# A change to a kernel

A Trainium2 kernel in Tile. Each change is traced through the code before it is run; then its result is given, and at the end why.

## The inputs

From the reference program:

~~~python
D_MODEL = 1024
BATCH = 1
SEQ = 1024
DEPTH = 1
CTX_LEN = 256
GRID_W = 64
HG_HEADS = 4
HG_DK = 128
HG_DV = 128
HG_WIDTH = HG_HEADS * HG_DK
HG_CHUNK = 64
RG_WIDTH = 512
RG_BLOCKS = 8
RG_BLOCK = RG_WIDTH // RG_BLOCKS
RG_CONV = 4
RG_C = 8.0
MIX_WIDTH = HG_WIDTH + RG_WIDTH
IN_COLS = 5 * HG_WIDTH + 2 * RG_WIDTH
D_FF = -(-8 * D_MODEL // (3 * 256)) * 256
N_MOD = 6
EPS = 1e-6
kernel_name = 'hybrid_hgrn2_rglru_prefix_dit_block'
_drawn_inputs = setup_inputs
def setup_inputs(seed: int = 0) -> dict:
    key = jax.random.key(seed)
    ks = jax.random.split(key, 24)
    def nrm(k, shape, scale):
        return scale * jax.random.normal(k, shape, jnp.float32)
    a0 = jax.random.uniform(ks[16], (DEPTH, 2, RG_WIDTH), jnp.float32, 0.9, 0.999)
    s = a0 ** (1.0 / RG_C)
    return {
        'x': nrm(ks[0], (BATCH, SEQ, D_MODEL), 1.0),
        'c': nrm(ks[1], (BATCH, D_MODEL), 1.0),
        'ctx': nrm(ks[2], (BATCH, CTX_LEN, D_MODEL), 1.0),
        'c_ctx': nrm(ks[3], (D_MODEL,), 1.0),
        'w_mod': nrm(ks[4], (DEPTH, D_MODEL, N_MOD * D_MODEL), 0.5 * D_MODEL ** -0.5),
        'b_mod': nrm(ks[5], (DEPTH, N_MOD * D_MODEL), 0.02),
        'norm_g': 1.0 + nrm(ks[6], (DEPTH, 4, D_MODEL), 0.02),
        'w_in': nrm(ks[7], (DEPTH, D_MODEL, IN_COLS), D_MODEL ** -0.5),
        'hg_lb_logits': nrm(ks[8], (DEPTH, 2, HG_WIDTH), 1.0),
        'hg_gnorm': 1.0 + nrm(ks[9], (DEPTH, HG_DV), 0.02),
        'rg_conv_w': nrm(ks[10], (DEPTH, RG_CONV, RG_WIDTH), RG_CONV ** -0.5),
        'rg_conv_b': nrm(ks[11], (DEPTH, RG_WIDTH), 0.02),
        'rg_w_a': nrm(ks[12], (DEPTH, 2, RG_BLOCKS, RG_BLOCK, RG_BLOCK), RG_BLOCK ** -0.5),
        'rg_b_a': nrm(ks[13], (DEPTH, 2, RG_WIDTH), 0.02),
        'rg_w_x': nrm(ks[14], (DEPTH, 2, RG_BLOCKS, RG_BLOCK, RG_BLOCK), RG_BLOCK ** -0.5),
        'rg_b_x': nrm(ks[15], (DEPTH, 2, RG_WIDTH), 0.02),
        'rg_lambda': jnp.log(s) - jnp.log1p(-s),
        'w_out': nrm(ks[17], (DEPTH, MIX_WIDTH, D_MODEL), MIX_WIDTH ** -0.5),
        'w_ffn_gate': nrm(ks[18], (DEPTH, D_MODEL, D_FF), D_MODEL ** -0.5),
        'w_ffn_up': nrm(ks[19], (DEPTH, D_MODEL, D_FF), D_MODEL ** -0.5),
        'w_ffn_down': nrm(ks[20], (DEPTH, D_FF, D_MODEL), D_FF ** -0.5),
    }
def setup_inputs(seed=0):
    import zlib
    import numpy as np
    out = dict(_drawn_inputs(seed))
    spreads = {}
    factors = {'ctx': 3.455,
     'norm_g': 4.122,
     'hg_gnorm': 76.477,
     'rg_b_a': 105.462,
     'rg_b_x': 92.507,
     'rg_conv_b': 8.404,
     'c_ctx': 3.589}
    for name, (base, spread) in spreads.items():
        noise = np.random.default_rng([zlib.crc32(name.encode()), seed]).standard_normal(out[name].shape)
        drawn = base * np.exp(spread * noise) if base else spread * noise
        out[name] = jnp.asarray(drawn.astype(out[name].dtype))
    for name, factor in factors.items():
        out[name] = (out[name] * factor).astype(out[name].dtype)
    return out
~~~

## The kernel

This version passes the check below.

~~~python
from contextlib import ExitStack
import numpy as np
import concourse.bass as bass
import concourse.tile as tile
from concourse import mybir
from concourse._compat import with_exitstack
F32 = mybir.dt.float32
F32R = mybir.dt.float32r
U8 = mybir.dt.uint8
AF = mybir.ActivationFunctionType
ALU = mybir.AluOpType
PSUM = bass.MemoryType.PSUM
DRAM = bass.MemoryType.DRAM
P = 128
D = 1024
KD = D // P
SEQ = 1024
CTX = 256
T = SEQ + CTX
HW_ = 512
NH = 4
FF = 2816
KF = FF // P
EPS = 1e-6
NR = 77
LEVELS = (1, 2, 4, 8, 16, 32)
def level_masks():
    s = np.arange(P)[:, None]
    t = np.arange(P)[None, :]
    out = [s == t]
    for m in LEVELS:
        out.append((s // (2 * m) == t // (2 * m)) & (s // m != t // m))
    return np.concatenate([x.astype(np.float32) for x in out], axis=1)
def view(base, off, dims):
    return bass.AP(base.tensor, base.offset + off, [base.ap[0], *dims])
@with_exitstack
def block_kernel(ctx: ExitStack, tc: tile.TileContext, x, c, cx, c_ctx, w_mod, b_mod, norm_g, w_in, lb_logits, gnorm,
                 conv_w, conv_b, w_a, b_a, w_x, b_x, lam, w_out, w_g, w_u, w_d, identity, masks, out):
    nc = tc.nc
    V, S, G, PE, SP = nc.vector, nc.scalar, nc.gpsimd, nc.tensor, nc.sync
    const = ctx.enter_context(tc.tile_pool(name="const", bufs=1))
    dram = ctx.enter_context(tc.tile_pool(name="dram", bufs=1, space=DRAM))
    psm = ctx.enter_context(tc.tile_pool(name="psm", bufs=4, space=PSUM))
    psx = ctx.enter_context(tc.tile_pool(name="psx", bufs=4, space=PSUM))
    sm = ctx.enter_context(tc.tile_pool(name="sm", bufs=4))
    def ps_mm():
        return psm.tile([P, 512], F32, tag="mm", name="mm")
    def ps_x():
        return psx.tile([P, 512], F32, tag="px", name="px")
    OMG = ((0, 4), (4, 7), (7, 8))
    om_d = [[dram.tile([e - a, P, 512], F32, name=f"om_d{a}{b}") for b in range(2)] for a, e in OMG]
    g_d = [[dram.tile([P, 512], F32, name=f"g_d{n}_{j}") for j in range(KF // 2)] for n in range(7)]
    mod_d = [dram.tile([1, D], F32, name=f"mod_d{j}") for j in range(4)]
    x1_d = [dram.tile([P, D], F32, name=f"x1_d{i}") for i in range(8)]
    ident = const.tile([P, P], F32, name="ident")
    SP.dma_start(ident, identity)
    setup = ExitStack()
    tmp0 = setup.enter_context(tc.tile_pool(name="tmp0", bufs=1, side="right"))
    rowc = tmp0.tile([16, P], F32, name="rowc")
    SP.dma_start(rowc[0:8], c)
    SP.dma_start(rowc[8:16], c_ctx)
    rows = tmp0.tile([NR, P], F32, name="rows")
    r0 = 0
    offs, small = {}, []
    for name, src, n in (("lb", lb_logits, 8), ("cw", conv_w, 16), ("cb", conv_b, 4), ("ba", b_a, 8), ("bx", b_x, 8), ("lam", lam, 8),
                         ("gn", gnorm, 1), ("bm", b_mod[0:16], 16), ("g0", norm_g[0:8], 8)):
        small.append((rows[r0:r0 + n], src))
        offs[name] = r0
        r0 += n
    mask = const.tile([P, 7, P], U8, name="mask")
    neg_half = const.tile([P, 8], F32, name="neg_half")
    V.memset(neg_half, -0.5)
    ones = const.tile([P, 1], F32, name="ones")
    V.memset(ones, 1.0)
    zeros = const.tile([P, 1], F32, name="zeros")
    V.memset(zeros, 0.0)
    pt = ps_x()
    PE.transpose(pt[:, :16], rowc, ident[:16, :16])
    cc = const.tile([P, 16], F32, name="cc")
    cs = const.tile([P, 16], F32, name="cs")
    V.tensor_copy(cc, pt[:, :16])
    S.activation(cs, pt[:, :16], AF.Sigmoid)
    c2 = const.tile([P, KD, 2], F32, name="c2")
    V.tensor_mul(c2, cs.rearrange("p (v k) -> p k v", v=2), cc.rearrange("p (v k) -> p k v", v=2))
    c4 = const.tile([P, KD, 4], F32R, name="c4")
    S.activation(c4[:, :, 0:2], c2, AF.Copy)
    V.tensor_sub(c4[:, :, 2:4], c2, c4[:, :, 0:2].bitcast(F32))
    cols = const.tile([P, NR], F32, name="cols")
    def col(name, j, n=1):
        return cols[:, offs[name] + j:offs[name] + j + n]
    def view1(ap, j):
        return ap[8 * j:8 * j + 8].rearrange("(o a) p -> o (a p)", o=1)
    def rstd_from(sumsq, n, width):
        ms = sm.tile([P, 4], F32, tag="ms", name="ms")
        V.tensor_scalar(ms[:, :width], sumsq, 1.0 / n, EPS, op0=ALU.mult, op1=ALU.add)
        rs = sm.tile([P, 4], F32, tag="rs", name="rs")
        G.tensor_tensor(rs[:, :width], ms[:, :width], neg_half[:, :width], op=ALU.pow)
        return rs
    def split(hi, lo, src):
        S.activation(hi, src, AF.Copy)
        V.tensor_sub(lo, src, hi.bitcast(F32))
    def mm3(ps, lh, ll, rh, rl, first, last):
        PE.matmul(ps, lh, rh, start=first, stop=False)
        PE.matmul(ps, lh, rl, start=False, stop=False)
        PE.matmul(ps, ll, rh, start=False, stop=last)
    def pool(name, side="left"):
        return tc.tile_pool(name=name, bufs=1, side=side, reuse_waits="tile")
    ph1 = ExitStack()
    hpool = ph1.enter_context(pool("hpool"))
    wpool = ph1.enter_context(pool("wpool"))
    BL = ((0, 512), (512, 512), (1024, 256))
    hh = [hpool.tile([P, KD, n], F32R, name=f"hh{b}") for b, (_, n) in enumerate(BL)]
    hl = [hpool.tile([P, KD, n], F32R, name=f"hl{b}") for b, (_, n) in enumerate(BL)]
    prepped = {}
    def prep_w(c0):
        raw = wpool.tile([P, KD, P], F32, tag="raw", name="raw", bufs=2)
        SP.dma_start(raw, w_in[:, c0:c0 + P].rearrange("(k p) f -> p k f", p=P))
        hi = wpool.tile([P, KD, P], F32R, tag="whi", name="whi", bufs=2)
        lo = wpool.tile([P, KD, P], F32R, tag="wlo", name="wlo", bufs=2)
        split(hi, lo, raw)
        prepped[c0] = hi, lo
    def inproj(c0, blocks, evac):
        if c0 not in prepped:
            prep_w(c0)
        hi, lo = prepped.pop(c0)
        for b in blocks:
            n = BL[b][1]
            ps = ps_mm()
            for k in range(KD):
                mm3(ps[:, :n], hi[:, k, :], lo[:, k, :], hh[b][:, k, :], hl[b][:, k, :], k == 0, k == KD - 1)
            evac(b, ps[:, :n])
    with pool("st") as st:
        xt = {}
        def load_x(b):
            for i in range(4 * b, 4 * b + (4 if b < 2 else 2)):
                xt[i] = st.tile([P, D], F32, tag="xt", name="xt", bufs=6)
                SP.dma_start(xt[i], x[i * P:(i + 1) * P, :] if i < 8 else cx[(i - 8) * P:(i - 7) * P, :])
        def norm_x(b):
            for i in range(4 * b, 4 * b + (4 if b < 2 else 2)):
                ss = sm.tile([P, 1], F32, tag="ss", name="ss")
                jk = st.tile([P, D], F32, tag="jk", name="jk")
                S.activation(jk, xt[i], AF.Square, accum_out=ss)
                rs = rstd_from(ss, D, 1)
                V.tensor_scalar_mul(xt[i], xt[i], rs[:, 0:1])
        def turn(b, k):
            pt = ps_x()
            n = BL[b][1]
            for i in range(n // P):
                PE.transpose(pt[:, i * P:(i + 1) * P], xt[4 * b + i][:, k * P:(k + 1) * P], ident)
            return pt[:, :n]
        pm = [ps_mm() for _ in range(4)]
        wms = []
        def load_wm(k):
            wms.append(st.tile([P, 2, D], F32, tag="wm", name="wm", bufs=3))
            for n in range(2):
                SP.dma_start(wms[k][:, n, :], w_mod[k * P:(k + 1) * P, n * D:(n + 1) * D])
        with tc.manual_schedule(engines={nc.sync.engine}):
            load_wm(0)
            load_wm(1)
            load_x(0)
            for k in range(2, KD):
                load_wm(k)
                for dst, src in small[2 * k - 4:2 * k - 2]:
                    SP.dma_start(dst, src)
            prep_w(0)
            load_x(1)
            prep_w(HW_)
            load_x(2)
            mk = st.tile([P, 7 * P], F32, name="mk")
            SP.dma_start(mk, masks)
        for k in range(KD):
            for n in range(4):
                wh = st.tile([P, 512], F32R, tag="wmh", name="wmh", bufs=3)
                wl = st.tile([P, 512], F32R, tag="wml", name="wml", bufs=3)
                split(wh, wl, wms[k][:, n // 2, n % 2 * 512:(n % 2 + 1) * 512])
                for i, w in enumerate((wh, wl)):
                    PE.matmul(pm[n][:4, :], c4[:, k, :], w, start=(k == 0 and i == 0), stop=(k == KD - 1 and i == 1))
        norm_x(0)
        xa = st.tile([P, KD, 512], F32, name="xa")
        for k in range(KD):
            S.activation(xa[:, k, :], turn(0, k), AF.Copy)
        pt = ps_x()
        PE.transpose(pt[:, :NR], rows, ident[:NR, :NR])
        V.tensor_copy(cols, pt[:, :NR])
        la = const.tile([P, 8], F32, name="la")
        lg = const.tile([P, 8], F32, name="lg")
        ls = const.tile([P, 8], F32, name="ls")
        ls2 = const.tile([P, 8], F32, name="ls2")
        lp = const.tile([P, 8], F32, name="lp")
        S.activation(la, col("lam", 0, 8), AF.Abs)
        S.activation(lg, la, AF.Sigmoid, scale=-1.0)
        V.tensor_scalar(ls, lg, -1.0, 2.0, op0=ALU.mult, op1=ALU.add)
        V.reciprocal(ls, ls)
        V.tensor_mul(ls, ls, lg)
        V.tensor_mul(ls2, ls, ls)
        V.tensor_scalar_mul(lp, ls2, 1.0 / 17.0)
        for n in (15, 13, 11, 9, 7, 5, 3):
            V.scalar_tensor_tensor(lp, lp, 1.0 / n, ls2, op0=ALU.add, op1=ALU.mult)
        V.scalar_tensor_tensor(lp, lp, 1.0, ls, op0=ALU.add, op1=ALU.mult)
        V.tensor_scalar_min(la, col("lam", 0, 8), 0.0)
        V.scalar_tensor_tensor(la, lp, -2.0, la, op0=ALU.mult, op1=ALU.add)
        loga = const.tile([P, 8], F32, name="loga")
        nloga = const.tile([P, 8], F32, name="nloga")
        V.tensor_scalar_mul(loga, la, 8.0)
        V.tensor_scalar_mul(nloga, la, -8.0)
        lbe = const.tile([P, 8], F32, name="lbe")
        lbr = const.tile([P, 8], F32, name="lbr")
        lb = const.tile([P, 8], F32, name="lb")
        omlb = const.tile([P, 8], F32, name="omlb")
        V.tensor_sub(lbe, col("lb", 0, 8), col("lb", 0, 8))
        S.activation(lbe, lbe, AF.Exp)
        V.reciprocal(lbr, lbe)
        V.tensor_mul(lbe, lbe, lbr)
        V.tensor_sub(lb, lbe, lbe)
        V.tensor_scalar(omlb, lb, -1.0, 1.0, op0=ALU.mult, op1=ALU.add)
        mrow = st.tile([4, 2 * D], F32, name="mrow")
        for n in range(4):
            if n % 2:
                V.tensor_copy(mrow[:, n * 512:(n + 1) * 512], pm[n][:4, :])
            else:
                S.activation(mrow[:, n * 512:(n + 1) * 512], pm[n][:4, :], AF.Copy)
        pt = ps_x()
        for j in range(16):
            PE.transpose(pt[:, 4 * j:4 * j + 4], mrow[:, j * P:(j + 1) * P], ident[0:4, 0:4])
        mcol = st.tile([P, 16, 2], F32, name="mcol")
        ptv = pt[:, 0:64].rearrange("p (j h v) -> p j h v", h=2, v=2)
        V.tensor_copy(mcol, ptv[:, :, 1, :])
        V.tensor_add(mcol, mcol, ptv[:, :, 0, :])
        V.tensor_add(mcol, mcol, col("bm", 0, 16).unsqueeze(2).to_broadcast([P, 16, 2]))
        V.scalar_tensor_tensor(mcol[:, 8:16, :], mcol[:, 8:16, :], 1.0, col("g0", 0, 8).unsqueeze(2).to_broadcast([P, 8, 2]),
                               op0=ALU.add, op1=ALU.mult)
        for b in range(3):
            n = BL[b][1]
            v = b // 2
            if b:
                norm_x(b)
            for k in range(KD):
                src = turn(b, k) if b else xa[:, k, :]
                hf = st.tile([P, 512], F32, tag="hf", name="hf", bufs=3)
                S.activation(hh[b][:, k, :], src, AF.Identity, bias=mcol[:, k, v:v + 1], scale=mcol[:, 8 + k, v:v + 1])
                V.tensor_scalar(hf[:, :n], src, mcol[:, 8 + k, v:v + 1], mcol[:, k, v:v + 1], op0=ALU.mult, op1=ALU.add)
                V.tensor_sub(hl[b][:, k, :], hf[:, :n], hh[b][:, k, :].bitcast(F32))
        V.tensor_copy(mask.rearrange("p a b -> p (a b)"), mk)
    setup.close()
    cur = [None]
    def slot(tag, shape, bufs):
        return cur[0].tile(shape, F32, tag=tag, name=tag, bufs=bufs)
    def mod_rows():
        for j in range(4):
            for n in range(2):
                acc = slot("acc", [P, 512], 1)
                c0 = (2 + j) * D + n * 512
                for k in range(KD):
                    rw = ogp.tile([P, 4, P], F32, tag="on", name="on", bufs=2).rearrange("p a b -> p (a b)")
                    SP.dma_start(rw, w_mod[k * P:(k + 1) * P, c0:c0 + 512])
                    if k == 0:
                        V.tensor_scalar_mul(acc, rw, c2[:, k, 0:1])
                    else:
                        V.scalar_tensor_tensor(acc, rw, c2[:, k, 0:1], acc, op0=ALU.mult, op1=ALU.add)
                    yield
                yield
                ps = ps_x()
                PE.matmul(ps[0:1, :], ones, acc, start=True, stop=True)
                br, gr = (slot("kt", [P, 4, P], 2).rearrange("p a b -> p (a b)") for _ in range(2))
                SP.dma_start(br[0:1, :], view1(b_mod, 2 + j)[:, n * 512:(n + 1) * 512])
                V.tensor_add(br[0:1, :], br[0:1, :], ps[0:1, :])
                if j != 1:
                    SP.dma_start(gr[0:1, :], view1(norm_g, {0: 1, 2: 2, 3: 3}[j])[:, n * 512:(n + 1) * 512])
                    V.scalar_tensor_tensor(br[0:1, :], br[0:1, :], 1.0 if j == 2 else 0.0, gr[0:1, :], op0=ALU.add, op1=ALU.mult)
                SP.dma_start(mod_d[j][:, n * 512:(n + 1) * 512], br[0:1, :])
    steps = mod_rows()
    def mod_steps(n):
        for _ in range(n):
            next(steps, None)
    def rg_gates():
        bd = slot("bd", [P, 4, 4, P], 1)
        G.memset(bd, 0.0)
        for d in range(2):
            for w, src in ((0, w_a), (1, w_x)):
                for e in range(2):
                    SP.dma_start(bd[e * 64:(e + 1) * 64, :, 2 * d + w, e * 64:(e + 1) * 64],
                                 src[d].rearrange("(t e) i j -> e i t j", e=2)[e])
        return bd
    def rg_unit(t, bd):
        ul = slot("ul", [P, 16, 67], 1)
        uc = slot("uc", [P, 259], 1)
        G.memset(ul[:, :, 0:2], 0.0)
        G.memset(ul[:, :, 66:67], 0.0)
        G.memset(uc[:, 0:2], 0.0)
        G.memset(uc[:, 258:259], 0.0)
        def ev_u(b, ps):
            if b < 2:
                S.activation(ul[:, 8 * b:8 * b + 8, 2:66], ps.rearrange("p (r w) -> p r w", w=64), AF.Copy)
            else:
                S.activation(uc[:, 2:258], ps, AF.Copy)
        inproj(5 * HW_ + t * P, (0, 1, 2), ev_u)
        run_later()
        v = slot("v", [P, T], 2)
        vl = v[:, 0:SEQ].rearrange("p (r w) -> p r w", w=64)
        V.tensor_scalar(vl, ul[:, :, 0:64], col("cw", t), col("cb", t), op0=ALU.mult, op1=ALU.add)
        V.tensor_scalar(v[:, SEQ:], uc[:, 0:CTX], col("cw", t), col("cb", t), op0=ALU.mult, op1=ALU.add)
        for j in range(1, 4):
            V.scalar_tensor_tensor(vl, ul[:, :, j:j + 64], col("cw", 4 * j + t), vl, op0=ALU.mult, op1=ALU.add)
            V.scalar_tensor_tensor(v[:, SEQ:], uc[:, j:j + CTX], col("cw", 4 * j + t), v[:, SEQ:], op0=ALU.mult, op1=ALU.add)
        gg = slot("gg", [P, SEQ], 2)
        def ev_g(b, ps):
            t2 = slot("t2", [P, 512], 2)
            S.activation(t2, ps, AF.Square, scale=0.044715 ** 0.5)
            V.scalar_tensor_tensor(t2, t2, 1.0, ps, op0=ALU.add, op1=ALU.mult)
            S.activation(t2, t2, AF.Sigmoid, scale=2.0 * (2.0 / np.pi) ** 0.5)
            V.tensor_mul(gg[:, b * 512:(b + 1) * 512], t2, ps)
        inproj(5 * HW_ + 512 + t * P, (0, 1), ev_g)
        rr, xx, tt = [], [], []
        for d in range(2):
            r = slot("r", [P, T], 2)
            ii = slot("ii", [P, T], 2)
            for o, n in BL:
                for w, dst, bn in ((0, r, "ba"), (1, ii, "bx")):
                    ps = ps_x()
                    PE.matmul(ps[:, :n], bd[:, t, 2 * d + w, :], v[:, o:o + n], start=True, stop=True)
                    S.activation(dst[:, o:o + n], ps[:, :n], AF.Sigmoid, bias=col(bn, 4 * d + t))
            th = slot("th", [P, T], 2)
            j = 4 * d + t
            S.activation(th, r, AF.Tanh, scale=nloga[:, j:j + 1])
            V.tensor_mul(ii, ii, v)
            rr.append(r)
            xx.append(ii)
            tt.append(th)
        for d in range(2):
            j = 4 * d + t
            S.activation(rr[d], rr[d], AF.Exp, scale=loga[:, j:j + 1])
            a2 = slot("a2", [P, T], 1)
            V.tensor_mul(a2, rr[d], rr[d])
            V.scalar_tensor_tensor(tt[d], a2, 1.0, tt[d], op0=ALU.add, op1=ALU.mult)
        hs = []
        for d in range(2):
            S.activation(tt[d], tt[d], AF.Sqrt)
            V.tensor_mul(xx[d], xx[d], tt[d])
            v2 = xx[d]
            def fl(a, o, n):
                return view(a, o + n - 1, [(-1, n)]) if d else a[:, o:o + n]
            V.tensor_tensor_scan(fl(v2, SEQ, CTX), fl(rr[d], SEQ, CTX), fl(v2, SEQ, CTX), initial=0.0, op0=ALU.mult, op1=ALU.add)
            last = v2[:, SEQ:SEQ + 1] if d else v2[:, T - 1:T]
            V.tensor_tensor_scan(fl(v2, 0, SEQ), fl(rr[d], 0, SEQ), fl(v2, 0, SEQ), initial=last, op0=ALU.mult, op1=ALU.add)
            hs.append(v2[:, 0:SEQ])
        V.tensor_add(hs[0], hs[0], hs[1])
        V.tensor_mul(gg, gg, hs[0])
        for b in range(2):
            SP.dma_start(om_d[0][b][t], gg[:, b * 512:(b + 1) * 512])
    def hg_unit(h):
        q = slot("q", [P, SEQ], 1)
        f = slot("f", [P, 2, T], 1)
        ww = [slot("ww", [P, 2, 512, 2], 2) for _ in range(2)]
        kc = slot("kc", [P, 2, CTX], 1)
        def ev_q(b, ps):
            s = slot("tmp", [P, 512], 2)
            S.activation(s, ps, AF.Sigmoid)
            V.tensor_mul(q[:, b * 512:(b + 1) * 512], s, ps)
        inproj(h * P, (0, 1), ev_q)
        run_later()
        for d in range(2):
            j = d * NH + h
            def ev_z(b, ps):
                o, n = BL[b]
                fv = f[:, d, o:o + n]
                kv = ww[b][:, 1, :, d] if b < 2 else kc[:, d, :]
                S.activation(fv, ps, AF.Sigmoid)
                S.activation(kv, ps, AF.Sigmoid, scale=-1.0)
                S.activation(fv, fv, AF.Identity, bias=lb[:, j:j + 1], scale=omlb[:, j:j + 1])
                S.activation(kv, kv, AF.Copy, scale=omlb[:, j:j + 1])
                mod_steps(3)
            inproj((1 + d) * HW_ + h * P, (0, 1, 2), ev_z)
        vt = slot("vt", [P, 10, P], 1)
        def ev_v(b, ps):
            n = BL[b][1]
            tmp = slot("tmp", [P, 512], 2)
            S.activation(tmp[:, :n], ps, AF.Copy)
            pv = ps_x()
            for i in range(n // P):
                PE.transpose(pv[:, i * P:(i + 1) * P], tmp[:, i * P:(i + 1) * P], ident)
            S.activation(vt[:, 4 * b:4 * b + n // P, :].rearrange("p a b -> p (a b)"), pv[:, :n], AF.Copy)
        inproj(3 * HW_ + h * P, (0, 1, 2), ev_v)
        s_t = [slot("st", [P, 8, P], 2) for _ in range(2)]
        for d in range(2):
            fc = f[:, d, SEQ:]
            pr = slot("pr", [P, CTX], 1)
            if d == 0:
                V.tensor_tensor_scan(view(pr, CTX - 1, [(-1, CTX)]), view(fc, CTX - 1, [(-1, CTX)]), zeros.to_broadcast([P, CTX]),
                                     initial=1.0, op0=ALU.mult, op1=ALU.add)
                V.tensor_mul(kc[:, 0, 0:CTX - 1], kc[:, 0, 0:CTX - 1], pr[:, 1:CTX])
            else:
                V.tensor_tensor_scan(pr, fc, zeros.to_broadcast([P, CTX]), initial=1.0, op0=ALU.mult, op1=ALU.add)
                V.tensor_mul(kc[:, 1, 1:CTX], kc[:, 1, 1:CTX], pr[:, 0:CTX - 1])
        pk = ps_x()
        for d in range(2):
            for i in range(2):
                PE.transpose(pk[:, (2 * d + i) * P:(2 * d + i + 1) * P], kc[:, d, i * P:(i + 1) * P], ident)
        kct = slot("kt", [P, 4, P], 2)
        S.activation(kct.rearrange("p a b -> p (a b)"), pk, AF.Copy)
        pu = ps_x()
        for d in range(2):
            for i in range(2):
                PE.matmul(pu[:, d * P:(d + 1) * P], kct[:, 2 * d + i, :], vt[:, 8 + i, :], start=(i == 0), stop=(i == 1))
        S.activation(s_t[0][:, 0, :], pu[:, 0:P], AF.Copy)
        S.activation(s_t[1][:, 7, :], pu[:, P:2 * P], AF.Copy)
        at = [slot("at", [P, 4, P], 2) for _ in range(2)]
        tot = [None, None]
        kss = [None, None]
        for b in range(2):
            w = ww[b]
            fv = f[:, :, b * 512:(b + 1) * 512]
            qv = q[:, b * 512:(b + 1) * 512]
            kss[b] = slot("kl", [P, 512], 3)
            V.tensor_add(kss[b], w[:, 1, :, 0], w[:, 1, :, 1])
            V.tensor_mul(w[:, 0, :, 1], qv, fv[:, 0, :])
            V.tensor_mul(w[:, 0, :, 0], qv, fv[:, 1, :])
            pl = ps_x()
            for i in range(4):
                PE.matmul(pl[:, i * P:(i + 1) * P], kss[b][:, i * P:(i + 1) * P], qv[:, i * P:(i + 1) * P], start=True, stop=True)
            V.copy_predicated(at[b], mask[:, 0:1, :].to_broadcast([P, 4, P]), pl.rearrange("p (c t) -> p c t", c=4))
            tot[b] = (fv, T, 512)
        for li, m in enumerate(LEVELS + (64,)):
            nb = 512 // (2 * m)
            for b in range(2):
                w = ww[b]
                kl = slot("kl", [P, 512], 3)
                S.activation(kl.rearrange("p (j h r) -> p j h r", h=2, r=m), view(w, 1024, [(4 * m, nb), (2 * m + 1, 2), (2, m)]), AF.Copy)
                pl = ps_x()
                for i in range(4):
                    PE.matmul(pl[:, i * P:(i + 1) * P], kl[:, i * P:(i + 1) * P],
                              view(w, i * 256, [(4 * m, 64 // m), (2 * m + 1, 2), (2, m)]), start=True, stop=True)
                plv = pl.rearrange("p (c t) -> p c t", c=4)
                if m < 64:
                    V.copy_predicated(at[b], mask[:, li + 1:li + 2, :].to_broadcast([P, 4, P]), plv)
                else:
                    S.activation(at[b][0:64, :, 64:128], plv[0:64, :, 64:128], AF.Copy)
                    S.activation(at[b][64:128, :, 0:64], plv[64:128, :, 0:64], AF.Copy)
                tv, ts, tn = tot[b]
                wp = view(w, 2 * m + 1, [(1024, 2), (4 * m, nb), (2, m)])
                wsv = view(w, 0, [(1024, 2), (4 * m, nb), (2, m)])
                V.tensor_mul(wp, wp, view(tv, 0, [(ts, 2), (2, nb), (0, m)]))
                V.tensor_mul(wsv, wsv, view(tv, ts + 1, [(-ts, 2), (2, nb), (0, m)]))
                nt = slot(f"tot{m}", [P, 2, nb], 2)
                V.tensor_mul(nt, view(tv, 0, [(ts, 2), (2, nb)]), view(tv, 1, [(ts, 2), (2, nb)]))
                tot[b] = (nt, nb, nb)
        pus = {}
        for b, d in ((0, 0), (1, 1), (1, 0), (0, 1)):
            pk = ps_x()
            for i in range(4):
                PE.transpose(pk[:, i * P:(i + 1) * P], view(ww[b], 1024 + i * 256 + d, [(2, P)]), ident)
            kt = slot("kt", [P, 4, P], 2)
            S.activation(kt.rearrange("p a b -> p (a b)"), pk, AF.Copy)
            pu = ps_x()
            cs_ = [4 * b + i for i in range(4)] if d == 0 else [4 * b + 3 - i for i in range(4)]
            cs_ = [cc for cc in cs_ if cc != (7 if d == 0 else 0)]
            for cc in cs_:
                i = cc % 4
                PE.matmul(pu[:, i * P:(i + 1) * P], kt[:, i, :], vt[:, cc, :], start=True, stop=True)
            for cc in cs_:
                i = cc % 4
                nx = cc + 1 if d == 0 else cc - 1
                V.scalar_tensor_tensor(s_t[d][:, nx, :], s_t[d][:, cc, :], tot[b][0][:, d, i:i + 1], pu[:, i * P:(i + 1) * P],
                                       op0=ALU.mult, op1=ALU.add)
        ons = []
        for b in range(2):
            po = ps_x()
            for i in range(4):
                cc = 4 * b + i
                o = po[:, i * P:(i + 1) * P]
                PE.matmul(o, at[b][:, i, :], vt[:, cc, :], start=True, stop=False)
                PE.matmul(o, view(ww[b], i * 256 + 1, [(2, P)]), s_t[0][:, cc, :], start=False, stop=False)
                PE.matmul(o, view(ww[b], i * 256, [(2, P)]), s_t[1][:, cc, :], start=False, stop=True)
            ss = sm.tile([P, 4], F32, tag="ss4", name="ss4")
            jk = slot("jk", [P, P], 1)
            for i in range(4):
                S.activation(jk, po[:, i * P:(i + 1) * P], AF.Square, accum_out=ss[:, i:i + 1])
            rs = rstd_from(ss, P, 4)
            on = ogp.tile([P, 4, P], F32, tag="on", name="on", bufs=2)
            V.tensor_mul(on, po.rearrange("p (c t) -> p c t", c=4), rs.unsqueeze(2).to_broadcast([P, 4, P]))
            ons.append(on)
        def turn_out():
            for b, on in enumerate(ons):
                pt = ps_x()
                for i in range(4):
                    PE.transpose(pt[:, i * P:(i + 1) * P], on[:, i, :], ident)
                S.activation(og[h][:, b * 512:(b + 1) * 512], pt, AF.Copy, scale=col("gn", 0))
        later.append(turn_out)
    later = []
    def run_later():
        while later:
            later.pop(0)()
    ogp = ph1.enter_context(pool("ogp"))
    og = [ogp.tile([P, SEQ], F32, name=f"og{h}") for h in range(NH)]
    with pool("hgp", "right") as cur[0]:
        for h in range(NH):
            hg_unit(h)
        for _ in steps:
            pass
    with pool("rgp", "right") as cur[0]:
        bd = rg_gates()
        for t in range(4):
            rg_unit(t, bd)
    ph2 = ExitStack()
    wop = ph2.enter_context(pool("wop", "right"))
    woh = [wop.tile([P, D], F32R, name=f"woh{k}") for k in range(KD)]
    wol = [wop.tile([P, D], F32R, name=f"wol{k}") for k in range(KD)]
    for h in range(NH):
        def ev_gt(b, ps):
            s = ogp.tile([P, 512], F32, tag="sg", name="sg", bufs=2)
            S.activation(s, ps, AF.Sigmoid)
            V.tensor_mul(s, s, ps)
            V.tensor_mul(s, s, og[h][:, b * 512:(b + 1) * 512])
            SP.dma_start(om_d[1][b][h] if h < 3 else om_d[2][b][0], s)
        inproj(4 * HW_ + h * P, (0, 1), ev_gt)
    for k in range(KD):
        r = (k + NH) % KD * P
        raw = wpool.tile([P, KD, P], F32, tag="raw", name="raw", bufs=2).rearrange("p a b -> p (a b)")
        SP.dma_start(raw, w_out[r:r + P, :])
        split(woh[k], wol[k], raw)
    ph1.close()
    ph3 = ExitStack()
    bp = ph3.enter_context(pool("bp"))
    whl = ph3.enter_context(pool("whl"))
    rawp = ph3.enter_context(pool("raw00"))
    bop = {n: [bp.tile([P, 4, 512], F32R, name=f"{n}{s}") for s in "hl"] for n in ("b11", "b21")}
    x1p = ph3.enter_context(pool("x1p"))
    fst = ExitStack()
    fpool = fst.enter_context(pool("fpool"))
    ff = [fpool.tile([P, KD, 512], F32, name=f"f{b}") for b in range(2)]
    def wsplit(src):
        hi = whl.tile([P, 4, P], F32R, tag="wh", name="wh", bufs=4)
        lo = whl.tile([P, 4, P], F32R, tag="wl", name="wl", bufs=4)
        split(hi, lo, src)
        return hi, lo
    raw_at = {(0, 0): rawp}
    def load_half(j, w, h):
        raw = raw_at[j % 2, h].tile([P, 4, 2 * P], F32, tag=f"r{w}", name=f"r{w}")
        SP.dma_start(raw, (w_g, w_u)[w][h * 512:(h + 1) * 512, 2 * j * P:(2 * j + 2) * P].rearrange("(k p) f -> p k f", p=P))
        return raw
    def load_ffn(j):
        raws.append(tuple(tuple(load_half(j, w, h) for h in range(2)) for w in range(2)))
    def prod(ps, lh, n):
        rh, rl = bop[n]
        for k in range(4):
            mm3(ps, lh[0][:, k, :], lh[1][:, k, :], rh[:, k, :], rl[:, k, :], k == 0, k == 3)
    def both(ops, bn, mk_ps):
        ps = [mk_ps(), mk_ps()]
        for i in range(2):
            prod(ps[i], wsplit(ops[i]), bn)
        return ps
    def put(n, src, k):
        split(bop[n][0][:, k, :], bop[n][1][:, k, :], src)
    op_st = ExitStack()
    op = op_st.enter_context(pool("op"))
    mg = op.tile([P, 3, D], F32, name="mg")
    for j in range(3):
        SP.dma_start(mg[:, j, :], mod_d[j].to_broadcast([P, D]))
    def om_load(i):
        omp = op if i % 2 else wop
        oml = omp.tile([P, KD, P], F32R, tag="oml", name="oml")
        omh = omp.tile([P, KD, P], F32R, tag="omh", name="omh")
        b, o = i // 4, (i % 4) * P
        for m, (a, e) in enumerate(OMG):
            raw = wop.tile([P, 4, P], F32, tag="omr", name="omr", bufs=2)
            SP.dma_start(raw[:, 0:e - a, :], om_d[m][b][:, :, o:o + P].rearrange("k p t -> p k t"))
            split(omh[:, a:e, :], oml[:, a:e, :], raw[:, 0:e - a, :])
        return omh, oml
    def out_mm(om):
        po = [ps_mm(), ps_mm()]
        for k in range(KD):
            for n in range(2):
                h = slice(n * 512, (n + 1) * 512)
                mm3(po[n], om[0][:, k, :], om[1][:, k, :], woh[k][:, h], wol[k][:, h], k == 0, k == KD - 1)
        return po
    def out_chain(i, po):
        xr = op.tile([P, D], F32, tag="xr", name="xr", bufs=2)
        SP.dma_start(xr, x[i * P:(i + 1) * P, :])
        ss = sm.tile([P, 2], F32, tag="ss2", name="ss2")
        x1 = x1p.tile([P, D], F32, tag="x1", name="x1", bufs=2)
        for n in range(2):
            S.activation(x1[:, n * 512:(n + 1) * 512], po[n], AF.Square, accum_out=ss[:, n:n + 1])
        s1 = sm.tile([P, 1], F32, tag="s1", name="s1")
        V.tensor_add(s1, ss[:, 0:1], ss[:, 1:2])
        rs = rstd_from(s1, D, 1)
        for n in range(2):
            V.scalar_tensor_tensor(x1[:, n * 512:(n + 1) * 512], po[n], rs[:, 0:1], mg[:, 0, n * 512:(n + 1) * 512],
                                   op0=ALU.mult, op1=ALU.mult)
        V.tensor_add(xr, x1, xr)
        SP.dma_start(x1_d[i], xr)
        sq = sm.tile([P, 1], F32, tag="s1", name="s1")
        S.activation(x1, xr, AF.Square, accum_out=sq)
        rs = rstd_from(sq, D, 1)
        V.scalar_tensor_tensor(x1, xr, rs[:, 0:1], mg[:, 2, :], op0=ALU.mult, op1=ALU.mult)
        V.tensor_add(x1, x1, mg[:, 1, :])
        return x1
    def out_turn(i, x1):
        b, o = i // 4, (i % 4) * P
        for g in range(2):
            pt = ps_x()
            for k in range(4):
                PE.transpose(pt[:, k * P:(k + 1) * P], x1[:, (4 * g + k) * P:(4 * g + k + 1) * P], ident)
            S.activation(ff[b][:, 4 * g:4 * g + 4, o:o + P], pt.rearrange("p (k t) -> p k t", k=4), AF.Copy)
    def right_sums(i):
        if i >= 4:
            t = slice((i - 4) * P, (i - 3) * P)
            b11, b21, b12, b22 = ff[0][:, 0:4, t], ff[0][:, 4:8, t], ff[1][:, 0:4, t], ff[1][:, 4:8, t]
            V.tensor_sub(b12, b22, b12)
            V.tensor_add(b11, b11, b12)
            V.tensor_sub(b21, b21, b11)
    raw0 = [load_half(0, w, 0) for w in range(2)]
    prev = None
    for i in range(8):
        po = out_mm(om_load(i))
        if prev is not None:
            out_turn(i - 1, prev)
            right_sums(i - 1)
        prev = out_chain(i, po)
        if i == 4:
            for k in range(KD):
                put("b11" if k < 4 else "b21", ff[0][:, k, :], k % 4)
    op_st.close()
    ph2.close()
    for at in ((0, 1), (1, 0), (1, 1)):
        raw_at[at] = ph3.enter_context(pool(f"raw{at[0]}{at[1]}", "right"))
    raws = []
    raw0 += [load_half(0, w, 1) for w in range(2)]
    raws.append(((raw0[0], raw0[2]), (raw0[1], raw0[3])))
    load_ffn(1)
    tp = ph3.enter_context(pool("tp", "right"))
    for n in ("t2", "t3", "t4", "t1", "b22"):
        bop[n] = [tp.tile([P, 4, 512], F32R, name=f"{n}{s}") for s in "hl"]
    def first(j):
        yield both([r[0][:, :, 0:P] for r in raws[j]], "b11", ps_mm)
        yield both([r[1][:, :, 0:P] for r in raws[j]], "b21", ps_x)
    begun = [list(first(0))]
    out_turn(7, prev)
    right_sums(7)
    def ev(tag, bufs):
        return evp.tile([P, 512], F32, tag=tag, name=tag, bufs=bufs)
    def pair(j):
        if j > 1:
            load_ffn(j)
            begun.append(list(first(j)))
        px, py = begun[j]
        g = {}
        def gated(n, up):
            S.activation(g[n], g[n], AF.Silu)
            V.tensor_mul(g[n], g[n], up)
        if j:
            u2 = [ev("u2", 4) for _ in range(2)]
            g["11"], cu = ev("g11", 2), ev("cu", 2)
        else:
            t, v = (x1p.tile([P, D], F32, tag="x1", name="x1", bufs=2) for _ in range(2))
            u2 = [t[:, 0:512], t[:, 512:1024]]
            g["11"], cu = v[:, 0:512], v[:, 512:1024]
        for i in range(2):
            S.activation(u2[i], px[i], AF.Copy)
        for i, t in enumerate((g["11"], cu)):
            V.tensor_add(t, u2[i], py[i])
        gated("11", cu)
        ops = {n: [] for n in ("s2", "s3", "a22", "s1", "s4")}
        for r in raws[j]:
            a11, a12, a21, a22 = r[0][:, :, 0:P], r[1][:, :, 0:P], r[0][:, :, P:], r[1][:, :, P:]
            V.tensor_add(a21, a21, a22)
            V.tensor_sub(a11, a21, a11)
            V.tensor_sub(a12, a12, a11)
            for n, t in (("s2", a11), ("s3", a11), ("a22", a22), ("s1", a21), ("s4", a12)):
                ops[n].append(t)
        px = both(ops["s2"], "t2", ps_mm)
        for i in range(2):
            V.tensor_sub(ops["s3"][i], ops["a22"][i], ops["s2"][i])
            V.tensor_add(u2[i], u2[i], px[i])
        yield
        py = both(ops["s3"], "t3", ps_x)
        yield
        px = both(ops["a22"], "t4", ps_mm) if j == 0 else None
        yield
        u3 = [ev("u3", 2) for _ in range(2)]
        for i in range(2):
            V.tensor_add(u3[i], u2[i], py[i])
        px = px or both(ops["a22"], "t4", ps_mm)
        g["21"], cu = ev("g21", 1), ev("cu", 2)
        for i, t in enumerate((g["21"], cu)):
            V.tensor_add(t, u3[i], px[i])
        gated("21", cu)
        py = both(ops["s1"], "t1", ps_x)
        g["22"] = ev("g22", 1)
        for i, t in enumerate((g["22"], u3[1])):
            V.tensor_add(t, u3[i], py[i])
            V.tensor_add(u2[i], u2[i], py[i])
        gated("22", u3[1])
        px = both(ops["s4"], "b22", ps_mm)
        g["12"] = ev("g12", 1)
        for i, t in enumerate((g["12"], u2[1])):
            V.tensor_add(t, u2[i], px[i])
        gated("12", u2[1])
        for n, t in ((0, g["11"]), (2, g["21"]), (4, g["22"])):
            SP.dma_start(g_d[n][j], t)
        q1, q2, q3, q4 = (ev("q", 4) for _ in range(4))
        V.tensor_add(q1, g["12"], g["22"])
        V.tensor_sub(q2, q1, g["11"])
        V.tensor_sub(q3, g["11"], g["12"])
        V.tensor_sub(q4, g["21"], q2)
        for n, t in ((1, q2), (3, q3), (5, q1), (6, q4)):
            SP.dma_start(g_d[n][j], t)
    it = pair(0)
    for n, b, k0 in (("t2", 0, 0), ("t3", 1, 0), ("t4", 0, 4)):
        for k in range(4):
            put(n, ff[b][:, k0 + k, :], k)
        if n == "t2":
            begun.append(list(first(1)))
        next(it)
    for k in range(4):
        V.tensor_sub(ff[1][:, k, :], ff[1][:, k + 4, :], ff[0][:, k, :])
        put("t1", ff[1][:, k, :], k)
    for k in range(4):
        put("b22", ff[1][:, k + 4, :], k)
    fst.close()
    evp = ph3.enter_context(pool("evp"))
    for _ in it:
        pass
    for j in range(1, KF // 2):
        for _ in pair(j):
            pass
    ph3.close()
    with pool("gsp", "right") as gsp, pool("wdp") as wdp:
        NJ = KF // 2
        wd = []
        late = {j: gsp.tile([P, D], F32, name=f"wd{j}") for j in (20, 21)}
        for j in range(KF):
            wd.append(late[j] if j in late else (gsp if j in (0, 2, 4) else wdp).tile([P, D], F32, name=f"wd{j}"))
        lo_, hi_ = slice(0, 512), slice(512, 1024)
        def ahead(n, j, dst, src):
            with tc.high_priority() if n == 0 and j < 3 else ExitStack():
                SP.dma_start(dst, src)
        def left(n, j):
            raw = gsp.tile([P, 512], F32, tag="gr", name="gr", bufs=3)
            ahead(n, j, raw, g_d[n][j])
            h = gsp.tile([P, 512], F32R, tag="gh", name="gh", bufs=6)
            lo = gsp.tile([P, 512], F32R, tag="gl", name="gl", bufs=6)
            split(h, lo, raw)
            return h, lo
        def right(n, j):
            a, b = wd[2 * j], wd[2 * j + 1]
            if n == 0:
                ahead(n, j, a[:, lo_], w_d[2 * j * P:(2 * j + 1) * P, lo_])
                src = a[:, lo_]
            elif n == 1:
                SP.dma_start(a[:, hi_], w_d[2 * j * P:(2 * j + 1) * P, hi_])
                SP.dma_start(b, w_d[(2 * j + 1) * P:(2 * j + 2) * P, :])
                V.tensor_sub(a[:, hi_], b[:, hi_], a[:, hi_])
                V.tensor_add(a[:, lo_], a[:, lo_], a[:, hi_])
                src = a[:, lo_]
            elif n == 3:
                src = a[:, hi_]
            elif n == 4:
                V.tensor_sub(a[:, hi_], b[:, lo_], a[:, lo_])
                src = a[:, hi_]
            elif n == 5:
                V.tensor_sub(a[:, lo_], b[:, hi_], a[:, lo_])
                src = a[:, lo_]
            else:
                src = b[:, hi_ if n == 6 else lo_]
            h = gsp.tile([P, 512], F32R, tag="wh", name="wh", bufs=6)
            lo = gsp.tile([P, 512], F32R, tag="wl", name="wl", bufs=6)
            split(h, lo, src)
            return h, lo
        def down(n, acc, hold=0):
            held = []
            for j in range(NJ):
                l, r = left(n, j), right(n, j)
                if j >= NJ - hold:
                    held.append((l, r))
                    continue
                for i in range(4):
                    mm3(acc[i], l[0][:, i * P:(i + 1) * P], l[1][:, i * P:(i + 1) * P], r[0], r[1], j == 0, j == NJ - 1)
            for i in range(4 if hold else 0):
                for m, (l, r) in enumerate(held):
                    mm3(acc[i], l[0][:, i * P:(i + 1) * P], l[1][:, i * P:(i + 1) * P], r[0], r[1], False, m == hold - 1)
                yield i
        def run(n, mk_ps):
            acc = [mk_ps() for _ in range(4)]
            for _ in down(n, acc):
                pass
            return acc
        ya, yb = [], []
        px = run(0, ps_x)
        p1 = [wdp.tile([P, 512], F32, name=f"p1{i}") for i in range(4)]
        for i in range(4):
            S.activation(p1[i], px[i], AF.Copy)
        ya = [wdp.tile([P, D], F32, name=f"ya{i}") for i in range(4)]
        yb = [wdp.tile([P, D], F32, name=f"yb{i}") for i in range(4)]
        m5 = wdp.tile([P, D], F32, name="m5")
        SP.dma_start(m5, mod_d[3].to_broadcast([P, D]))
        ssa = sm.tile([P, 4], F32, name="ssa")
        ssb = sm.tile([P, 4], F32, name="ssb")
        jk = wdp.tile([P, 512], F32, name="jk")
        def done_half(y, i, ss, h):
            S.activation(jk, y[i][:, h], AF.Square, accum_out=ss[:, i:i + 1])
            V.tensor_mul(y[i][:, h], y[i][:, h], m5[:, h])
        py = run(1, ps_mm)
        for i in range(4):
            V.tensor_add(ya[i][:, hi_], p1[i], py[i])
        px = run(3, ps_x)
        for i in range(4):
            V.tensor_add(yb[i][:, hi_], ya[i][:, hi_], px[i])
        py = run(4, ps_mm)
        for i in range(4):
            V.tensor_add(yb[i][:, lo_], yb[i][:, hi_], py[i])
            done_half(yb, i, ssb, lo_)
        px = run(5, ps_x)
        def finish(y, i, r, ss, h):
            xr = wdp.tile([P, D], F32, tag="xr", name="xr", bufs=3)
            SP.dma_start(xr, x1_d[r // P])
            s2 = sm.tile([P, 1], F32, tag="s2", name="s2")
            S.activation(jk, y[:, h], AF.Square, accum_out=s2)
            V.tensor_add(s2, s2, ss[:, i:i + 1])
            rs = rstd_from(s2, D, 1)
            V.tensor_mul(y[:, h], y[:, h], m5[:, h])
            for n in (lo_, hi_):
                V.scalar_tensor_tensor(y[:, n], y[:, n], rs[:, 0:1], xr[:, n], op0=ALU.mult, op1=ALU.add)
                SP.dma_start(out[r:r + P, n], y[:, n])
        for i in range(4):
            V.tensor_add(yb[i][:, hi_], yb[i][:, hi_], px[i])
            V.tensor_add(ya[i][:, hi_], ya[i][:, hi_], px[i])
        py = run(6, ps_mm)
        for i in range(4):
            finish(yb[i], i, 512 + i * P, ssb, hi_)
        for i in range(4):
            V.tensor_add(ya[i][:, hi_], ya[i][:, hi_], py[i])
            done_half(ya, i, ssa, hi_)
        px = [ps_x() for _ in range(4)]
        for i in down(2, px, 5):
            V.tensor_add(ya[i][:, lo_], p1[i], px[i])
            finish(ya[i], i, i * P, ssa, lo_)
_SHAPES = {
    'x': (SEQ, D), 'c': (8, P), 'ctx': (CTX, D), 'c_ctx': (8, P), 'w_mod': (D, 6 * D), 'b_mod': (48, P), 'norm_g': (32, P),
    'w_in': (D, 7 * HW_), 'hg_lb_logits': (8, P), 'hg_gnorm': (1, P), 'rg_conv_w': (16, P), 'rg_conv_b': (4, P),
    'rg_w_a': (2, 8, 64, 64), 'rg_b_a': (8, P), 'rg_w_x': (2, 8, 64, 64), 'rg_b_x': (8, P), 'rg_lambda': (8, P),
    'w_out': (D, D), 'w_ffn_gate': (D, FF), 'w_ffn_up': (D, FF), 'w_ffn_down': (FF, D),
}
def kernel(**inputs):
    import concourse.bacc as _bacc
    from concourse.bass_utils import run_bass_kernel_spmd as _run
    nc = _bacc.Bacc("TRN2", target_bir_lowering=False, num_devices=1)
    arrays, args = {}, []
    for name, shape in _SHAPES.items():
        arrays[f"in_{name}"] = np.ascontiguousarray(inputs[name]).reshape(shape)
    arrays["in_identity"] = np.eye(P, dtype=np.float32)
    arrays["in_masks"] = level_masks()
    for name, a in arrays.items():
        args.append(nc.dram_tensor(name, a.shape, mybir.dt.from_np(a.dtype), kind="ExternalInput").ap())
    args.append(nc.dram_tensor("out_0", (SEQ, D), F32, kind="ExternalOutput").ap())
    with tile.TileContext(nc) as tc:
        block_kernel(tc, *args)
    r = _run(nc, [arrays], core_ids=[0])
    return r.results[0]["out_0"].reshape(1, SEQ, D)
~~~

## The check

Each version is built for the chip and then run in the instruction-level simulator with its race detector on. The run must end, and the outputs must be finite and agree with the reference within bounds. A version can fail by a data race, a semaphore race, a deadlock, NaN or inf, wrong values, a read of memory that it has not written, or a refusal by the build. The simulator fills memory that was never written with NaN and refuses most reads of bytes that still belong to an earlier tile. Tile gives a tile its slot at its first write; tiles of one tag take their slots in the order in which the code first writes them, while other ready work may be reordered; a deadlock over slots is found when the kernel is built.

## Change 1, to the kernel above

~~~diff
--- before.py
+++ after.py
@@ -670,6 +670,8 @@
         for i in range(2):
             V.tensor_sub(ops["s3"][i], ops["a22"][i], ops["s2"][i])
             V.tensor_add(u2[i], u2[i], px[i])
+        while finish_pair:
+            finish_pair.pop(0)()
         yield
         py = both(ops["s3"], "t3", ps_x)
         yield
@@ -684,6 +686,7 @@
             V.tensor_add(t, u3[i], px[i])
         gated("21", cu)
         py = both(ops["s1"], "t1", ps_x)
+        yield
         g["22"] = ev("g22", 1)
         for i, t in enumerate((g["22"], u3[1])):
             V.tensor_add(t, u3[i], py[i])
@@ -694,6 +697,8 @@
         for i, t in enumerate((g["12"], u2[1])):
             V.tensor_add(t, u2[i], px[i])
         gated("12", u2[1])
+        finish_pair.append(lambda: left_sums(j, g))
+    def left_sums(j, g):
         for n, t in ((0, g["11"]), (2, g["21"]), (4, g["22"])):
             SP.dma_start(g_d[n][j], t)
         q1, q2, q3, q4 = (ev("q", 4) for _ in range(4))
@@ -703,6 +708,7 @@
         V.tensor_sub(q4, g["21"], q2)
         for n, t in ((1, q2), (3, q3), (5, q1), (6, q4)):
             SP.dma_start(g_d[n][j], t)
+    finish_pair = []
     it = pair(0)
     for n, b, k0 in (("t2", 0, 0), ("t3", 1, 0), ("t4", 0, 4)):
         for k in range(4):
@@ -717,11 +723,17 @@
         put("b22", ff[1][:, k + 4, :], k)
     fst.close()
     evp = ph3.enter_context(pool("evp"))
+    next(it)
+    for j in range(1, KF // 2):
+        nxt = pair(j)
+        if j == 1:
+            next(nxt)
+        for _ in it:
+            pass
+        it = nxt
     for _ in it:
         pass
-    for j in range(1, KF // 2):
-        for _ in pair(j):
-            pass
+    finish_pair.pop()()
     ph3.close()
     with pool("gsp", "right") as gsp, pool("wdp") as wdp:
         NJ = KF // 2
@@ -738,7 +750,8 @@
             ahead(n, j, raw, g_d[n][j])
             h = gsp.tile([P, 512], F32R, tag="gh", name="gh", bufs=6)
             lo = gsp.tile([P, 512], F32R, tag="gl", name="gl", bufs=6)
-            split(h, lo, raw)
+            with tc.high_priority() if n == 0 and j < 3 else ExitStack():
+                split(h, lo, raw)
             return h, lo
         def right(n, j):
             a, b = wd[2 * j], wd[2 * j + 1]
@@ -763,7 +776,8 @@
                 src = b[:, hi_ if n == 6 else lo_]
             h = gsp.tile([P, 512], F32R, tag="wh", name="wh", bufs=6)
             lo = gsp.tile([P, 512], F32R, tag="wl", name="wl", bufs=6)
-            split(h, lo, src)
+            with tc.high_priority() if n == 0 and j < 3 else ExitStack():
+                split(h, lo, src)
             return h, lo
         def down(n, acc, hold=0):
             held = []
~~~

### Trace

1. The diff, hunk by hunk.
 - In `pair`, before the first yield: `while finish_pair: finish_pair.pop(0)()`.
 - After `py = both(ops["s1"], "t1", ps_x)`: a fourth yield, with two `px` PSUM banks live across it.
 - End of `pair`: the writes to `g_d` and the `q1..q4` sums move into `left_sums(j, g)`, queued as a lambda. Tags g11 (2), g21, g22, g12 (1 each), q (4); tiles [128,512] F32.
 - `finish_pair = []` placed before `it = pair(0)`.
 - Driver: `next(it)`, then pairs 1..10; pair 1 alone is advanced to its first yield before pair 0 finishes. Then `finish_pair.pop()()`.
 - `left` and `right` in the down phase: `split` gets high priority for n == 0, j < 3. Tags gh, gl, wh, wl (6 each).

2. Names. `pair` is a generator whose body reads `finish_pair` and `left_sums` only when it runs. Both are bound before the first `next(it)`. The lambda holds `j` and `g` of its own generator frame, not the driver's `j`, so each deferred call gets its own pair. `left_sums` has no yield, so calling it issues its instructions. `ev` needs `evp`; during pair 0's first part the list is empty, so nothing calls `ev` before `evp` exists.

3. Yield counts. Pair 0 gets three `next(it)` in the t2/t3/t4 loop and stops after the `t4` product. t1 and b22 are then put, `fst.close()` runs, `evp` opens. The new `next(it)` runs u3, g21, the s1 product with "t1", and stops at the fourth yield. bop["t1"] was written by the preceding puts. b22 is needed only after that yield. Every operand is written before it is read.

4. Driver trips.
 - j=1: `nxt = pair(1)`, advanced to yield 1: u2, g11, cu, raw sums, s2 product. List empty. Pair 0 then finishes; list [L0].
 - j=2: `pair(2)` is made but not started. Pair 1 finishes from yield 1, past its own pop; list [L0, L1].
 - j=3: pair 2 runs; its pop issues L0, L1; at its end the list is [L2].
 - Middle, j=7: pair 6 runs, pops L5, appends L6.
 - j=10: pair 9 runs, pops L8, appends L9. Final `for _ in it`: pair 10 pops L9 and appends L10; the last `.pop()()` issues L10.
 All eleven pairs issue seven writes each. No `g_d` tile stays unwritten.

5. Are `raws` and `begun` indexed correctly? Both hold entries 0 and 1 before the driver. Pair 2 does `load_ffn(2)`, giving index 2, and so on in order. Pool `raw_at[0, h]` has one slot per tag; raws[0]'s last reader is pair 0's s4 split, issued before pair 2 starts. Pair 1's in-place raw updates follow `begun[1]`, issued during the t2 trip, so its products read the original blocks and those reads are tracked.

6. PSUM, tag mm (4 slots). When pair 1 starts, begun[1] holds two. Pair 0's t4 pair was read by the g21/cu adds. Pair 1's s2 product takes two, freed by `V.tensor_add(u2[i], u2[i], px[i])`. Pair 0's s4 takes two more: at most four. Tag px: pair 0's s1 pair plus begun[1]'s pair is four; pair 1's reads of py free two before its s3 needs two. Each tile is a full [128,512] F32 bank, so no two live tiles share a bank.

7. Multi-buffered evp tags across the overlap. u2: pair 0 uses x1p halves, pair 1 takes two, pair 2 two: four slots. g11: pair 0's is in x1p; pairs 1 and 2 take two slots while L1 is still queued: two slots suffice. Pair 3's g11 comes after L1 was issued. u3: pair 0's two are last read before pair 1 requests its own. cu: pair 0's, then pair 1's; the next reuses pair 0's, already read. x1p receives no later x1 tile, so pair 0's g11 half keeps its bytes until L0.

8. Single-slot tags: is there a cycle? Pair 1's g21 first write (`V.tensor_add(t, u3[i], px[i])`) comes in the code before L0, which still reads pair 0's g21. With one slot, that write needs L0's `q4` subtraction and DMA first. The same holds for g22 and g12. In strict program order on the Vector queue this would stop for ever. Stated rule: first writes of one tag keep code order; other ready work may be reordered.

9. Is L0 ready independently of pair 1's blocked write? q1 reads g12 and g22 of pair 0; q2 reads q1 and g11 of pair 0; q4 reads g21 of pair 0 and q2. They take the first four q slots. Their DMAs go to `g_d[n][0]`. Pair 0's g22 and g12 are the first of their tags, so they wait on nobody. Their products need wh/wl slots: pair 0's s4 splits precede pair 1's s3 splits in tag order, and pair 1's earlier s2 splits drain into a product with free banks. L0 depends on nothing behind the blocked write, so no cycle of dependences exists. L1 needs q slots again, freed by L0's DMAs and q readers.

10. Does the printed code already rely on such a first write ahead of old readers? `load_x(1)` first-writes xt[6] and xt[7] with six slots, before the code issues `norm_x(0)` and the transposes that read xt[0] and xt[1]. `load_wm(3)` does likewise with three slots. There the blocked engine is SP and the readers sit elsewhere; here L0's sums sit on the blocked write's own engine. That part therefore rests on the reordering rule, and nothing in these sections puts Vector under manual scheduling.

11. Steady state: pair j's g21 follows L(j-1), issued before pair j's first yield. The inversion occurs once, for pairs 0 and 1.

12. Operands and space. The moved sums are SBUF F32 on Vector, same forms as before. Tags, shapes and `bufs` are unchanged, so evp's total stays at 17 tiles of 2 KiB. No engine is newly given PSUM.

13. High-priority splits. For j = 0, 1, 2, gr has three slots and gh/gl/wh/wl six; wd[0], wd[2], wd[4] are in gsp. The split reads `raw` after the DMA from `g_d[0][j]`, whose writer is issued in L0..L2, and `a[:, lo_]` after its load. Priority changes choice among ready work, not the dependences. Tag order within gh and wh is still j = 0, 1, 2. Bytes from ph3's pools are awaited tile by tile through the `reuse_waits="tile"` of the new pools `gsp` and `wdp`; the loads beside these splits already ran ahead under that regime.

14. Values: the same sums and products with the same operands, PSUM groups still started and stopped by `mm3` inside one `prod`, so interleaving pairs cannot split a group. `g_d` reads follow writes in code order.

15. Weighing. The riskiest access is pair 1's write of the single g21 slot ahead of queued L0. It closes because L0's inputs all come from pair 0 and its q slots are free, provided that ready Vector work is moved forward as stated. If that failed, the build would report a deadlock. The forecast is a pass.

Verdict before the run: it passes the check (chance of passing: 84 in 100).

### Result

The version passed the check.

## Why change 1 passed

A near version produced NaN or inf:

~~~text
NonfiniteError: g_d0_0_75 has 65536 nan elements, 100%
~~~

From that version to this one:

~~~diff
--- before.py
+++ after.py
@@ -671,6 +671,6 @@
             V.tensor_sub(ops["s3"][i], ops["a22"][i], ops["s2"][i])
             V.tensor_add(u2[i], u2[i], px[i])
-        if finish_pair:
-            finish_pair.pop()()
+        while finish_pair:
+            finish_pair.pop(0)()
         yield
         py = both(ops["s3"], "t3", ps_x)
~~~

After the driver's j=2 trip, `finish_pair` holds two entries, L0 and L1. Pair 1 passed its own drain while advanced to its first yield, when the list was empty, and pair 0 queued L0 only afterwards. Pair 2 meets both. `while finish_pair:` with `pop(0)()` issues L0 and then L1, so every later pair finds one entry and the closing `finish_pair.pop()()` finds only L10. All eleven pairs write their seven `g_d` tiles.

The near version took one entry, the newest. Pair 2 issued L1 and left L0 at the bottom, pairs 3 to 10 each took the newest entry, and the final pop took L10. L0 never ran, so no `g_d[n][0]` was written. The message fits: `g_d0_0_75` is pair 0's n=0 tile, and 65536 elements is 128 x 512, all NaN from the fill of unwritten memory. This follows from the code and the message.

The other risk is pair 1's first write to the one-slot `g21`, `g22` and `g12` tags, traced ahead of L0, which reads their old contents. L0 needs only pair 0's values and free `q` slots, and the stated rule lets ready work move forward. The build found no slot deadlock.

On a chip. No chip run of this version is shown, and a pass in the simulator leaves that open.

The trace in hindsight. The forecast was right. Step 4 decided it: it carried the list as [L0], then [L0, L1], and had pair 2 issue both, which is exactly what the near version failed to do. Step 15 ranked the single `g21` slot above this as the riskiest access; the near version's failure lay in the drain instead, which step 4 had already closed. Steps 8 to 10 left one doubt, whether L0's Vector sums could be placed ahead of pair 1's blocked write; that rested on the stated reordering rule, and the passing build settles it for this version.

To carry over. When a software-pipelined change defers closures to a list, write out the list after each driver trip, including an iteration advanced early past its own drain, and confirm that every entry is issued. Then check any one-slot tag whose next write is traced before the deferred readers.
